# A change to a kernel

A Trainium2 kernel in raw Bass. Each change is traced through the code before it is run; then its result is given, and at the end why.

## The inputs

From the reference program:

~~~python
D_MODEL = 1024
BATCH = 1
SEQ = 256
DEPTH = 4
GRID_W = 64
CTX_LEN = 256
N_MIXERS = 3
D_FF = 4 * D_MODEL
RMS_EPS = 1e-6
ROPE_BASE = 10000.0
Q_BLOCK = 128
FOURIER_GROUPS = 4
DIFF_HEADS = D_MODEL // 128
DIFF_HEAD_DIM = D_MODEL // (2 * DIFF_HEADS)
DIFF_V_DIM = 2 * DIFF_HEAD_DIM
MLA_HEADS = 16
MLA_NOPE_DIM = 64
MLA_ROPE_DIM = 32
MLA_V_DIM = 64
MLA_Q_RANK = 256
MLA_KV_RANK = 128
MLA_DOWN = MLA_Q_RANK + MLA_KV_RANK + MLA_ROPE_DIM
N_FOURIER = (DEPTH + 2) // 3
N_DIFF = (DEPTH + 1) // 3
N_MLA = DEPTH // 3
DEPTH_2 = 1
N_META = 16
MIX_WIDTH = D_MODEL
POOL_WIDTH = MIX_WIDTH // 2
POOL_WINDOWS = (2, 4, 8, 16)
N_POOL_GROUPS = 4
POOL_GROUP = POOL_WIDTH // N_POOL_GROUPS
GLA_HEADS = 4
GLA_VDIM = MIX_WIDTH - POOL_WIDTH
GLA_HEAD_V = GLA_VDIM // GLA_HEADS
GLA_KDIM = GLA_VDIM // 2
GLA_HEAD_K = GLA_KDIM // GLA_HEADS
GATE_RANK = 16
GATE_NORMALIZER = 16.0
CHUNK = 64
N_GROUPS = 4
EXPERTS_PER_GROUP = 4
N_EXPERTS = N_GROUPS * EXPERTS_PER_GROUP
EPS = 1e-6
def setup_inputs(seed=0):
    out = dict(first_inputs(seed))
    for name, value in second_inputs(seed + 1).items():
        if name != "x":
            out[name + "_2"] = value
    return out
def setup_inputs(seed=0):
    import zlib
    import numpy as np
    out = dict(_drawn_inputs(seed))
    spreads = {}
    factors = {'diff_lambda_q1': 7.6,
     'diff_subln_g': 3.131,
     'mla_q_norm_g': 8.0,
     'mla_kv_norm_g': 8.0,
     'b_router_group_2': 21.829,
     'b_router_expert_2': 4.819}
    for name, (base, spread) in spreads.items():
        noise = np.random.default_rng([zlib.crc32(name.encode()), seed]).standard_normal(out[name].shape)
        drawn = base * np.exp(spread * noise) if base else spread * noise
        out[name] = __import__('jax').numpy.asarray(drawn.astype(out[name].dtype))
    for name, factor in factors.items():
        out[name] = (out[name] * factor).astype(out[name].dtype)
    return out
~~~

## The kernel

This version passes the check below. Parts that the changes do not touch are left out, as marked.

~~~python
from contextlib import ExitStack
import numpy as np
import concourse.bass as bass
from concourse import mybir
F32 = mybir.dt.float32
F32R = mybir.dt.float32r
ACT = mybir.ActivationFunctionType
ALU = mybir.AluOpType
AX = mybir.AxisListType
P = 128
D = 1024
KT = D // P
LAT = 256
CTX = 256
TOK = LAT + CTX
# ... lines 16 to 24 left out
HEADS = 8
HALF = 64
O_BATCH = 4
MLA_HEADS = 16
NOPE, ROPE = 64, 32
QD = NOPE + ROPE
Q_RANK, KV_RANK = 256, 128
GLA_HEADS = 4
CHUNK = 64
EXPERTS = 16
RING = 4
RAW = 4
AHEAD = RING - 1
BANKS = 4
ATTENTION_BANKS = {"diff": (4, 5, 6, 7), "mla": (5, 6, 7)}
PANEL = KT * P
VEC_ROWS = {}
# ... lines 42 to 55 left out
class Plan:
    def __init__(self):
        self.tiles = []
        self.aux = []
        self.loaded = [0] * RAW
        self.at = {}
        self.units = []
        self.panels = []
    def phase(self, name, units=(), tiles=(), aux=(), frees=()):
        self.at[name] = {"unit": len(self.units), "panel": len(self.panels), "tile": len(self.tiles), "aux": len(self.aux)}
        k = 0
        first = len(self.panels)
        self.panels += [None] * len(frees)
        for panels, dmas in units:
# ... lines 70 to 73 left out
            for place, panel in enumerate(panels):
                free = frees[panel]
                if isinstance(free, int):
                    free = ("tile_done", len(self.tiles) + free + 1)
                self.panels[first + panel] = (len(self.units), place, free)
                k += 1
            self.units.append((first + max(panels) + 1, slot, self.loaded[slot]))
        assert k == len(frees)
        self.tiles += tiles
        self.aux += aux
AUX_AT = {}
def diff_aux():
    tiles = []
# ... lines 87 to 100 stand in the diff
        if h >= O_BATCH:
# ... lines 102 to 109 stand in the diff
    def add(what, h, i, signal, value):
        AUX_AT["mla", what, h, i] = len(tiles)
        tiles.append((signal, value))
    for turn in range(MLA_HEADS + 2):
        h = turn - 1
        for i in range(2):
            if h >= 1:
                add("turn_p", h - 1, i, "mla_pt_lo", 2 * (h - 1) + i + 1)
            if 0 <= h < MLA_HEADS:
                add("score", h, i, "mla_exp", 2 * h + i + 1)
        if turn < MLA_HEADS:
            add("turn_v", turn, 0, "mla_v_lo", turn + 1)
    return tiles
# ... lines 123 to 128 left out
def signals(name, first, n):
    return [(name, first + i + 1) for i in range(n)]
X_AT = {"four0": 0, "mlp0": 8, "diffo": 40, "mlp1": 48, "mlao": 80, "mlp2": 88, "four3": 120,
        "mlp3": 128, "wout": 160, "moe": 168}
def mlp_tiles(layer):
    tiles = []
# ... lines 135 to 163 left out
PLAN = make_plan()
# ... lines 165 to 176 left out
NORM_AT = {name: i for i, (name, _, _) in enumerate(NORMS)}
# ... lines 178 to 184 left out
def build_program(nc, a, out):
    ctx = ExitStack()
    sems = {}
    def s(name):
        if name not in sems:
            sems[name] = ctx.enter_context(nc.semaphore(name))
        return sems[name]
    with ctx:
        base = 16512
        at = {}
# ... lines 195 to 205 left out
        H_hi = sb("h_hi", [P, KT, TOK], F32R)
        H_lo = sb("h_lo", [P, KT, TOK], F32R)
        G_hi = sb("g_hi", [P, KT, TOK], F32R)
        G_lo = sb("g_lo", [P, KT, TOK], F32R)
        x_rows = sb("x_rows", [P, 4, D], over=at["g_hi"])
        W_hi = [sb(f"w_hi{r}", [P, PANEL], F32R) for r in range(RING)]
        W_lo = [sb(f"w_lo{r}", [P, PANEL], F32R) for r in range(RING)]
        w_raw = [sb(f"w_raw{r}", [P, KT, 2, P]) for r in range(RAW)]
        ident = sb("ident", [P, P])
        ones = sb("ones", [P, P])
        eps = sb("eps", [P, 1])
# ... lines 217 to 222 left out
        subln = sb("subln", [P, 1])
# ... lines 224 to 242 left out
        q_f = sb("q_f", [P, TOK])
        k_f = sb("k_f", [P, TOK])
        v_f = q_f
        q_hi, q_lo = sb("q_hi", [P, TOK], F32R), sb("q_lo", [P, TOK], F32R)
        k_hi, k_lo = sb("k_hi", [P, TOK], F32R), sb("k_lo", [P, TOK], F32R)
        v_hi, v_lo = sb("v_hi", [P, 4, P], F32R), sb("v_lo", [P, 4, P], F32R)
        p_raw = [[sb(f"p_raw{r}{j}", [P, TOK]) for j in range(2)] for r in range(2)]
        p_all = sb("p_all", [P, 2 * TOK + 2 * CTX])
        pt_hi, pt_lo = sb("pt_hi", [P, 6, LAT], F32R), sb("pt_lo", [P, 6, LAT], F32R)
# ... lines 252 to 255 left out
        o_rows, o_g = norm_buf[:O_BATCH], norm_buf[4]
        o_sum = sb("o_sum", [P, 4 * HEADS], over=at["lam_in"])
        o_inv = sb("o_inv", [P, 4 * HEADS], over=at["lam_prod"])
        squares = p_raw[0][0]
# ... lines 260 to 339 left out
        psum = [ctx.enter_context(nc.psum_tensor(f"bank{b}", [P, 512], F32)) for b in range(8)]
        bank = psum[:BANKS]
# ... lines 342 to 348 left out
        def vcols(name, first=0, n=None):
# ... lines 350 to 354 left out
        def attention_tile(phase, what, h, i=0):
            n, ring = AUX_AT[phase, what, h, i], ATTENTION_BANKS[phase]
            return PLAN.at[phase]["aux"] + n + 1, psum[ring[n % len(ring)]]
# ... lines 358 to 527 left out
        def _(act):
            def split_hi(n, i=None, tiles=0, raws=0):
                if isinstance(i, int):
                    n, i = n + i * MLP_TILES, None
                unit, place, _ = PLAN.panels[n]
                _, slot, value = PLAN.units[unit]
                act.wait_ge(s(f"raw_in{slot}"), later(value, i, raws))
                if n >= RING:
                    name, freed = PLAN.panels[n - RING][2]
                    act.wait_ge(s(name), later(freed, i, tiles))
                act.activation(W_hi[n % RING][:, :].rearrange("p (k c) -> p k c", c=P),
                               w_raw[slot][:, :, place, :], ACT.Copy).then_inc(s("w_hi"), 1)
# ... lines 540 to 597 left out
                        act.wait_ge(s("tile_done"), t + 1)
# ... lines 599 to 605 left out
                        act.wait_ge(s("tile_done"), t + 1)
# ... lines 607 to 611 left out
                p0, t0 = at0["panel"], at0["tile"]
# ... lines 613 to 621 left out
                            act.wait_ge(s("tile_done"), later(t0 + j + 1, b, MLP_TILES))
# ... lines 623 to 635 left out
            act.wait_ge(s("tile_done"), 1)
            act.activation(vec[:, 0, 0:VEC_COUNT[0]], bank[0][:, 0:VEC_COUNT[0]], ACT.Copy).then_inc(s("vec"), 1)
            act.wait_ge(s("vec"), 1)
            act.activation(silu_t[:, :, :], vcols("c", 0, 16).rearrange("p (s k) -> p s k", s=2),
                           ACT.Exp, scale=-1.0).then_inc(s("silu_exp"), 1)
            t0 = PLAN.at["xin"]["tile"]
            for k in range(KT):
                act.wait_ge(s("tile_done"), t0 + k + 1)
                act.activation(X[:, k, :], bank[(t0 + k) % BANKS][:, :], ACT.Copy).then_inc(s("x_cols"), 1)
            t0 = PLAN.at["vecs"]["tile"]
            act.wait_ge(s("tile_done"), t0 + 1)
# ... lines 647 to 664 left out
            def exps(h, tiles):
                def scaled(qt):
                    n = TOK if qt < 2 else CTX
                    act.wait_ge(s("z_mix"), 4 * h + qt + 1)
                    act.activation(p_raw[qt % 2][1][:, 0:n], p_raw[qt % 2][1][:, 0:n], ACT.Identity,
                                   scale=z_mix[:, 2 * qt + 1:2 * qt + 2]).then_inc(s("p_scaled"), 1)
                for qt in tiles:
                    n = TOK if qt < 2 else CTX
                    for j in range(2):
                        i = 2 * qt + j
                        act.wait_ge(s("neg_max"), 8 * h + i + 1)
                        if 4 * h + qt >= 2:
                            act.wait_ge(s("p_mix"), 4 * h + qt - 1)
                        _, ps = attention_tile("diff", "score", h, i)
                        act.activation(p_raw[qt % 2][j][:, 0:n], ps[:, 0:n], ACT.Exp,
                                       bias=neg_max[:, i:i + 1], accum_out=z[:, i:i + 1]).then_inc(s("p_exp"), 1)
                    if qt > tiles[0]:
                        scaled(qt - 1)
                scaled(tiles[-1])
            def diff_attention():
                t0, p0 = PLAN.at["diff"]["tile"], PLAN.at["diff"]["panel"]
                def take(turn, j, dst, scale=1.0):
                    t = t0 + 3 * turn + j
                    act.wait_ge(s("tile_done"), t + 1)
                    if j == 2:
                        act.wait_ge(s("qk_lo"), 2 * turn + 1)
# ... lines 691 to 753 stand in the diff
            mod_norm("mlp1", 1, TOK)
            mlp(1, TOK, True, ("mix2", TOK))
            def down_outputs():
                t0, p0 = PLAN.at["mlad"]["tile"], PLAN.at["mlad"]["panel"]
                rotary = slice(HALF, HALF + ROPE)
                def take(j, dst):
                    b = bank[(t0 + j) % BANKS]
                    act.wait_ge(s("tile_done"), t0 + j + 1)
                    src = b[:, 0:LAT] if j < 2 else b[:, :] if j == 2 else b[rotary, :]
                    act.activation(dst, src, ACT.Copy).then_inc(s("down_out"), 1)
                split_hi(p0 + AHEAD)
                for j, dst in enumerate((cq_f[:, 0, :], cq_f[:, 1, :], ckv_f[:, :])):
                    take(j, dst)
                act.wait_ge(s("down_out"), 3)
                act.activation(norm_buf[0][:, :], cq_f[:, :, :].rearrange("p a b -> p (a b)"), ACT.Square).then_inc(s("down_sq"), 1)
                act.activation(norm_buf[1][:, :], ckv_f[:, :], ACT.Square).then_inc(s("down_sq"), 1)
                act.wait_ge(s("down_sum"), 1)
                act.activation(norm_buf[2][:, 0:LAT], pv_ps[:, 0:LAT], ACT.Sqrt, bias=eps[:, 0:1],
                               scale=1.0 / Q_RANK).then_inc(s("down_root"), 1)
                act.wait_ge(s("down_sum"), 2)
                act.activation(norm_buf[3][:, :], sum_ps[:, :], ACT.Sqrt, bias=eps[:, 0:1],
                               scale=1.0 / KV_RANK).then_inc(s("down_root"), 1)
# ... lines 776 to 778 left out
                for k in range(2):
                    ins = act.activation(cq_f[:, k, :], norm_buf[4][:, k * LAT:(k + 1) * LAT], ACT.Identity,
                                         scale=vcol("mla_q_norm_g", k))
# ... lines 782 to 786 left out
                act.activation(ckv_f[:, :], norm_buf[5][:, :], ACT.Identity,
                               scale=vcol("mla_kv_norm_g")).then_inc(s("down_g"), 1)
# ... lines 789 to 792 left out
            def mla_attention():
                t0, p0 = PLAN.at["mla"]["tile"], PLAN.at["mla"]["panel"]
                split_after = {0: [3], 3: [4], 7: [5, 6], 11: [], 15: [7]}
                for turn in range(MLA_HEADS + 2):
                    h = turn - 1
                    if h >= 1:
                        for i in range(2):
                            done, ps = attention_tile("mla", "turn_p", h - 1, i)
                            act.wait_ge(s("aux_done"), done)
                            act.activation(mpt_hi[:, 2 * i:2 * i + 2, :].rearrange("p a b -> p (a b)"), ps[:, :],
                                           ACT.Copy).then_inc(s("mla_pt_hi"), 1)
                    for i in range(2):
                        if 0 <= h < MLA_HEADS:
                            _, ps = attention_tile("mla", "score", h, i)
# ... lines 807 to 809 left out
                            act.activation(mp_raw[i][:, :], ps[:, :], ACT.Exp, bias=m_max[:, i:i + 1],
                                           accum_out=m_z[:, i:i + 1]).then_inc(s("mla_exp"), 1)
                        if turn < MLA_HEADS and i == 0:
                            t = t0 + 2 * turn
                            act.wait_ge(s("tile_done"), t + 1)
                            if turn:
                                act.wait_ge(s("mla_q_lo"), turn)
                            act.activation(mq_f[0:QD, :], bank[t % BANKS][0:QD, 0:LAT], ACT.Copy,
                                           scale=QD ** -0.5).then_inc(s("mla_qkv"), 1)
                    if turn < MLA_HEADS:
                        act.wait_ge(s("tile_done"), t + 2)
# ... lines 821 to 833 left out
                    if turn < MLA_HEADS:
                        j = turn % 2
                        done, ps = attention_tile("mla", "turn_v", turn)
# ... lines 837 to 854 left out
            act.wait_ge(s("tile_done"), PLAN.at["meta"]["tile"] + 1)
# ... lines 856 to 860 left out
            for k in range(KT):
                done = KT * NORM_AT["final"] + k + 1
# ... lines 863 to 876 left out
                    act.wait_ge(s("tile_done"), t0 + i + 1)
# ... lines 878 to 910 left out
                    ps = mix_tile("turn_v", i)
# ... lines 912 to 932 left out
                    ps = mix_tile("score", i)
# ... lines 934 to 1003 left out
        def _(pe):
            def split_product(dst, w_hi, w_lo, r_hi, r_lo, start, stop):
                pe.matmul(dst, w_hi, r_hi, start=start, stop=False)
                pe.matmul(dst, w_hi, r_lo, start=False, stop=False)
                return pe.matmul(dst, w_lo, r_hi, start=False, stop=stop)
            def wait_bank(t, i=None, step=KT):
                if t >= BANKS:
                    name, value = PLAN.tiles[t - BANKS]
                    pe.wait_ge(s(name), later(value, i, step))
            def panel_product(n, t, r_hi, r_lo, c, i=None, ready=None, rows=P):
                if isinstance(i, int):
                    n, t, i = n + i * MLP_TILES, t + i * MLP_TILES, None
                pe.wait_ge(s("panel_ready"), later(n + 1, i, MLP_TILES))
                wait_bank(t, i)
                dst = bank[t % BANKS][0:rows, 0:c.stop - c.start]
                for k in range(KT):
                    if ready:
                        ready(k)
                    w = slice(k * P, k * P + rows)
                    ins = split_product(dst, W_hi[n % RING][:, w], W_lo[n % RING][:, w], r_hi[:, k, c],
                                        r_lo[:, k, c], k == 0, k == KT - 1)
                ins.then_inc(s("tile_done"), 1)
# ... lines 1026 to 1038 left out
                            ins.then_inc(s("tile_done"), 1)
# ... lines 1040 to 1062 left out
            def fourier(name, streams, norm_name):
# ... lines 1064 to 1070 left out
                            pe.wait_ge(s("tile_done"), t - tt - (n_tok + 2))
# ... lines 1072 to 1076 left out
                        ins.then_inc(s("tile_done"), 1)
# ... lines 1078 to 1093 left out
                        ins.then_inc(s("tile_done"), 1)
# ... lines 1095 to 1097 left out
                for m in range(KT):
                    n = PLAN.at[name]["panel"] + m
                    panel_product(n, t + m, H_hi, H_lo, slice(0, streams * LAT),
                                  ready=lambda k: pe.wait_ge(s("four_lo"), f0 + (n_tok + 2) * (k // 2) + n_tok + k % 2 + 1))
            def mlp(layer, n_cols, with_mod):
                at0 = PLAN.at[f"mlp{layer}"]
                p0, t0 = at0["panel"], at0["tile"]
                h0 = KT * BLOCKS * layer
                ready = h_ready(f"mlp{layer}")
# ... lines 1107 to 1133 left out
            pe.transpose(bank[0][:, 0:VEC_COUNT[0]], vec_rows[0:VEC_COUNT[0], 0, :],
                         ident[0:VEC_COUNT[0], 0:VEC_COUNT[0]]).then_inc(s("tile_done"), 1)
# ... lines 1136 to 1140 left out
            for k in range(KT):
# ... lines 1142 to 1145 left out
                ins.then_inc(s("tile_done"), 1)
# ... lines 1147 to 1154 left out
            ins.then_inc(s("tile_done"), 1)
# ... lines 1156 to 1158 left out
            pe.matmul(bank[(t0 + 1) % BANKS][:, 0:2], ones[0:1, :], lam_row[:, 0:2], start=True, stop=True).then_inc(s("tile_done"), 1)
# ... lines 1160 to 1166 left out
            mlp(0, TOK, True)
            def take_aux(phase, what, h, i=0):
                n, banks = AUX_AT[phase, what, h, i], len(ATTENTION_BANKS[phase])
                if n >= banks:
                    name, value = PLAN.aux[PLAN.at[phase]["aux"] + n - banks]
                    pe.wait_ge(s(name), value)
                return attention_tile(phase, what, h, i)[1]
            def diff_attention():
# ... lines 1175 to 1239 stand in the diff
                for m in range(2, KT):
# ... lines 1241 to 1247 stand in the diff
                first_products([p0, p0 + 1, p0 + 2], t0, H_hi, H_lo, [slice(0, LAT), slice(0, LAT), slice(0, TOK)],
                               h_ready("mix2"))
                pe.wait_ge(s("down_sq"), 1)
                for k in range(2):
                    ins = pe.matmul(pv_ps[:, 0:LAT], ones[:, :], norm_buf[0][:, k * LAT:(k + 1) * LAT], start=(k == 0), stop=(k == 1))
                ins.then_inc(s("down_sum"), 1)
                pe.wait_ge(s("down_sq"), 2)
                pe.matmul(sum_ps[:, :], ones[:, :], norm_buf[1][:, :], start=True, stop=True).then_inc(s("down_sum"), 1)
                panel_product(p0 + 3, t0 + 3, H_hi, H_lo, slice(0, TOK), rows=QD)
            def mla_attention():
                t0, p0 = PLAN.at["mla"]["tile"], PLAN.at["mla"]["panel"]
                pe.wait_ge(s("mv_zero"), 1)
                for turn in range(MLA_HEADS + 2):
                    h = turn - 1
                    for i in range(2):
                        if h >= 1:
                            pe.wait_ge(s("mla_mix"), 2 * h)
                            dst = take_aux("mla", "turn_p", h - 1, i)
# ... lines 1266 to 1269 left out
                            ins.then_inc(s("aux_done"), 1)
                        if 0 <= h < MLA_HEADS:
# ... lines 1272 to 1275 left out
                            split_product(dst[:, :], mq_hi[0:QD, q], mq_lo[0:QD, q], mk_hi[0:QD, :], mk_lo[0:QD, :],
                                          True, True).then_inc(s("aux_done"), 1)
                    if turn < MLA_HEADS:
                        t = t0 + 2 * turn
                        n = p0 + [0, 1, 4, 5][turn // 4]
                        pe.wait_ge(s("panel_ready"), n + 1)
# ... lines 1282 to 1287 left out
                        ins.then_inc(s("tile_done"), 1)
                        n = p0 + 2 + turn // 8
                        pe.wait_ge(s("panel_ready"), n + 1)
# ... lines 1291 to 1293 left out
                        split_product(bank[(t + 1) % BANKS][:, :], W_hi[n % RING][:, w], W_lo[n % RING][:, w], ckv_hi[:, :],
                                      ckv_lo[:, :], True, True).then_inc(s("tile_done"), 1)
# ... lines 1296 to 1327 left out
            ins.then_inc(s("tile_done"), 1)
# ... lines 1329 to 1336 left out
            def done(ins):
# ... lines 1338 to 1347 left out
                    ps = mix_tile("turn_v", h)
# ... lines 1349 to 1352 left out
                ps = mix_tile("turn_v", 4)
# ... lines 1354 to 1374 left out
                    ps = mix_tile("score", i)
# ... lines 1376 to 1511 left out
        def _(dve):
# ... lines 1513 to 1518 left out
            def split_lo_at(n, i=None):
                if isinstance(i, int):
                    n, i = n + i * MLP_TILES, None
                dve.wait_ge(s("w_hi"), later(n + 1, i, MLP_TILES))
                split_lo(n)
# ... lines 1524 to 1574 left out
                dve.wait_ge(s("tile_done"), later(t + 1, i, MLP_TILES))
# ... lines 1576 to 1627 left out
            def mlp(layer, streams, with_mod, next_norm):
                at0 = PLAN.at[f"mlp{layer}"]
                p0, t0 = at0["panel"], at0["tile"]
# ... lines 1631 to 1633 left out
                def lo(j, b):
# ... lines 1635 to 1673 left out
            dve.tensor_reduce(lam_row[:, 0:2], lam_prod[:, :, :], AX.X, ALU.add).then_inc(s("lam"), 1)
# ... lines 1675 to 1678 left out
            dve.wait_ge(s("tile_done"), PLAN.at["vecs"]["tile"] + 2)
            dve.tensor_copy(lam_col[:, :], bank[(PLAN.at["vecs"]["tile"] + 1) % BANKS][:, 0:2]).then_inc(s("lam_col"), 1)
            dve.wait_ge(s("dft_hi"), 1)
            dve.tensor_tensor(dft_lo[:, :, :], dft[:, :, :], dft_hi[:, :, :].bitcast(F32), ALU.subtract).then_inc(s("dft_lo"), 1)
# ... lines 1683 to 1692 left out
            def mixes(h, tiles):
                def mix(qt):
                    n = TOK if qt < 2 else CTX
                    pair = slice(2 * qt, 2 * qt + 2)
                    dve.wait_ge(s("p_exp"), 8 * h + 2 * qt + 2)
                    dve.reciprocal(z_inv[:, pair], z[:, pair]).then_inc(s("z_inv"), 1)
                    dve.wait_ge(s("z_inv"), 4 * h + qt + 1)
                    dve.tensor_tensor(z_mix[:, pair], z_inv[:, pair], lam_col[:, :], ALU.mult).then_inc(s("z_mix"), 1)
                    dve.wait_ge(s("p_scaled"), 4 * h + qt + 1)
                    first = qt * TOK if qt < 2 else 2 * TOK + (qt - 2) * CTX
                    dve.scalar_tensor_tensor(p_all[:, first:first + n], p_raw[qt % 2][0][:, 0:n],
                                             z_mix[:, 2 * qt:2 * qt + 1], p_raw[qt % 2][1][:, 0:n], ALU.mult,
                                             ALU.add).then_inc(s("p_mix"), 1)
                for qt in tiles:
                    n = TOK if qt < 2 else CTX
                    for j in range(2):
                        done, ps = attention_tile("diff", "score", h, 2 * qt + j)
                        dve.wait_ge(s("aux_done"), done)
                        dve.tensor_reduce(neg_max[:, 2 * qt + j:2 * qt + j + 1], ps[:, 0:n], AX.X, ALU.max,
                                          negate=True).then_inc(s("neg_max"), 1)
                    if qt > tiles[0]:
                        mix(qt - 1)
                mix(tiles[-1])
            swap16 = [i ^ 16 for i in range(32)]
            def diff_attention():
                p0 = PLAN.at["diff"]["panel"]
                def rotate_latents(turn, j, f):
                    dve.wait_ge(s("qkv"), 3 * turn + j + 1)
                    r = 2 * turn + j
                    if r:
                        dve.wait_ge(s("roped"), r)
                    dve.stream_shuffle(turned, f[:, 0:LAT], swap16).then_inc(s("rope_step"), 1)
                    dve.tensor_tensor(straight, f[:, 0:LAT], rope[:, 0, :], ALU.mult)
                    dve.wait_ge(s("rope_step"), 2 * r + 1)
                    dve.tensor_tensor(turned, turned, rope[:, 1, :], ALU.mult).then_inc(s("rope_step"), 1)
                    dve.wait_ge(s("rope_step"), 2 * r + 2)
                    dve.tensor_tensor(f[:, 0:LAT], straight, turned, ALU.add).then_inc(s("roped"), 1)
                def scale_output(h):
# ... lines 1731 to 1780 stand in the diff
                    add_gated(m, PLAN.at[name]["tile"] + m, 0, layer, 2 * KT, streams)
                    if m:
                        add_square(f"mlp{layer}", streams * LAT, m - 1)
                add_square(f"mlp{layer}", streams * LAT, KT - 1)
            dve.tensor_scalar(subln[:, :], vcol("diff_subln_g"), 1.0 - LAM_INIT, None, ALU.mult)
            norm_rest("mix1", TOK)
            dve.wait_ge(s("rope_in"), 16)
            diff_attention()
            output_added("diffo", 1, 2)
            norm_rest("mlp1", TOK)
            mlp(1, 2, True, ("mix2", TOK))
            def down_outputs():
                p0 = PLAN.at["mlad"]["panel"]
                rotary = slice(HALF, HALF + ROPE)
                split_lo_at(p0 + AHEAD)
                dve.wait_ge(s("down_root"), 1)
                dve.reciprocal(norm_buf[2][:, 0:LAT], norm_buf[2][:, 0:LAT]).then_inc(s("down_inv"), 1)
# ... lines 1798 to 1802 left out
                dve.reciprocal(norm_buf[3][:, :], norm_buf[3][:, :]).then_inc(s("down_inv"), 1)
# ... lines 1804 to 1806 left out
                dve.tensor_tensor(cq_lo[:, :, :], cq_f[:, :, :], cq_hi[:, :, :].bitcast(F32), ALU.subtract).then_inc(s("down_lo"), 1)
# ... lines 1808 to 1810 left out
                dve.tensor_tensor(ckv_lo[:, :], ckv_f[:, :], ckv_hi[:, :].bitcast(F32), ALU.subtract).then_inc(s("down_lo"), 1)
# ... lines 1812 to 1815 left out
                dve.tensor_tensor(mk_lo[rotary, :], kv_f[rotary, :], mk_hi[rotary, :].bitcast(F32),
                                  ALU.subtract).then_inc(s("mla_k_lo"), 1)
            swap8 = [i ^ 8 for i in range(32)]
            def rotate(x, rows, r, buf):
# ... lines 1820 to 1828 left out
                dve.tensor_tensor(x, m_straight[rows, 0:LAT], m_turned[rows, 0:LAT], ALU.add).then_inc(s("rope32_done"), 1)
            def mla_attention():
# ... lines 1831 to 1833 left out
                for turn in range(MLA_HEADS + 2):
                    h = turn - 1
                    on = 0 <= h < MLA_HEADS
                    for i in range(2):
                        if h >= 1:
                            _, ps = attention_tile("mla", "turn_p", h - 1, i)
# ... lines 1840 to 1843 left out
                        if on:
                            done, ps = attention_tile("mla", "score", h, i)
# ... lines 1846 to 1869 left out
                    if turn < MLA_HEADS:
                        j = turn % 2
                        half = slice(j * HALF, (j + 1) * HALF)
                        _, ps = attention_tile("mla", "turn_v", turn)
# ... lines 1874 to 1991 left out
                dve.wait_ge(s("tile_done"), t + 1)
# ... lines 1993 to 2106 left out
        turn = where[f // (2 * n_freq)] * inv_freq[f % n_freq][:, None]
# ... lines 2108 to 2122 left out
~~~

## The check

Each version is built for the chip and then run in the instruction-level simulator with its race detector on. The run must end, and the outputs must be finite and agree with the reference within bounds. A version can fail by a data race, a semaphore race, a deadlock, NaN or inf, wrong values, a read of memory that it has not written, or a refusal by the build. The simulator fills memory that was never written with NaN and refuses most reads of bytes that still belong to an earlier tile. The race detector takes semaphore waits and drains, with what follows from them, as order. Queue order serves between TensorE's matmuls and transposes, except in the row-tile case below; on another engine it does not order a compute instruction's write after an earlier compute instruction's read, whatever the distance. It also counts as data races, when nothing orders them, two engines on one PSUM bank and 32-partition quadrant, reads included; two matmuls from different row tiles of one tiling mode into one bank and quadrant; and two Pool instructions in which different Q7 cores both read or both write the same 16 partitions, the cores being counted from each operand's start partition. A wait on an engine's compute instruction covers its earlier compute instructions. Most reads of SBUF or PSUM bytes last written under another tensor's name are refused, padding included.

## Change 1, to the kernel above

~~~diff
--- before.py
+++ after.py
@@ -87,14 +87,11 @@
     def add(what, h, i, signal, value):
         AUX_AT["diff", what, h, i] = len(tiles)
         tiles.append((signal, value))
-    for turn in range(HEADS + 1 + O_BATCH):
+    for turn in range(HEADS):
         h = turn - 1
-        on = 0 <= h < HEADS
+        on = h >= 0
         if on:
-            for i in range(4):
-                add("score", h, i, "p_exp", 8 * h + i + 1)
-        if on:
-            for i in range(4, 8):
+            for i in range(8):
                 add("score", h, i, "p_exp", 8 * h + i + 1)
             for i in range(3):
                 add("turn_p", h, i, "pt_lo", 3 * h + i + 1)
@@ -102,8 +99,17 @@
             add("turn_o", h - O_BATCH, 0, "o_g", h - O_BATCH + 1)
         if on:
             add("pv", h, 0, "o_sq", h + 1)
-        if turn < HEADS:
-            add("turn_v", turn, 0, "v_lo", turn + 1)
+        add("turn_v", turn, 0, "v_lo", turn + 1)
+    last = HEADS - 1
+    for i in range(8):
+        add("score", last, i, "p_exp", 8 * last + i + 1)
+    add("turn_o", O_BATCH - 1, 0, "o_g", O_BATCH)
+    for i in range(3):
+        add("turn_p", last, i, "pt_lo", 3 * last + i + 1)
+    for h in range(O_BATCH, last):
+        add("turn_o", h, 0, "o_g", h + 1)
+    add("pv", last, 0, "o_sq", last + 1)
+    add("turn_o", last, 0, "o_g", last + 1)
     return tiles
 def mla_aux():
     tiles = []
@@ -691,63 +697,76 @@
                     elif turn:
                         act.wait_ge(s("qk_lo"), 2 * turn - 1 + j)
                     act.activation(dst[:, :], bank[t % BANKS][:, :], ACT.Copy, scale=scale).then_inc(s("qkv"), 1)
-                for turn in range(HEADS + 1 + O_BATCH):
+                def turn_weights(h):
+                    for i in range(3):
+                        done, ps = attention_tile("diff", "turn_p", h, i)
+                        act.wait_ge(s("aux_done"), done)
+                        act.activation(pt_hi[:, 2 * i:2 * i + 2, :].rearrange("p a b -> p (a b)"), ps[:, :],
+                                       ACT.Copy).then_inc(s("pt_hi"), 1)
+                def output_roots(first, n):
+                    c = slice(4 * first, 4 * (first + n))
+                    act.wait_ge(s("o_sq"), first + n)
+                    act.activation(o_inv[:, c], o_sum[:, c], ACT.Sqrt, bias=eps[:, 0:1],
+                                   scale=1.0 / P).then_inc(s("o_root"), 1)
+                def head_output(h):
+                    done, ps = attention_tile("diff", "turn_o", h)
+                    act.wait_ge(s("aux_done"), done)
+                    if h:
+                        act.wait_ge(s("o_lo"), h)
+                    act.activation(o_g[:, :], ps[:, :], ACT.Identity, scale=subln[:, 0:1]).then_inc(s("o_g"), 1)
+                    act.wait_ge(s("o_g"), h + 1)
+                    act.activation(G_hi[:, h, :], o_g[:, :], ACT.Copy).then_inc(s("o_hi"), 1)
+                def head_rows(h):
+                    done, ps = attention_tile("diff", "pv", h)
+                    act.wait_ge(s("aux_done"), done)
+                    act.activation(o_rows[h % O_BATCH][:, :], ps[:, :], ACT.Copy)
+                    if h:
+                        act.wait_ge(s("o_sq"), h)
+                    for tt in range(4):
+                        c = slice(tt * P, (tt + 1) * P)
+                        ins = act.activation(squares[:, c], ps[:, c], ACT.Square,
+                                             accum_out=o_sum[:, 4 * h + tt:4 * h + tt + 1])
+                    ins.then_inc(s("o_sq"), 1)
+                for turn in range(HEADS):
                     h = turn - 1
-                    on = 0 <= h < HEADS
+                    on = h >= 0
                     ready = h - O_BATCH
-                    if turn < HEADS:
-                        split_hi(p0 + 3 * turn + AHEAD)
+                    split_hi(p0 + 3 * turn + AHEAD)
                     if on:
                         exps(h, (0, 1))
-                    if turn < HEADS:
-                        take(turn, 0, q_f, HALF ** -0.5)
+                    take(turn, 0, q_f, HALF ** -0.5)
                     if on:
                         exps(h, (2, 3))
-                    if turn < HEADS:
-                        split_hi(p0 + 3 * turn + 1 + AHEAD)
-                        take(turn, 1, k_f)
+                    split_hi(p0 + 3 * turn + 1 + AHEAD)
+                    take(turn, 1, k_f)
                     if on:
-                        for i in range(3):
-                            done, ps = attention_tile("diff", "turn_p", h, i)
-                            act.wait_ge(s("aux_done"), done)
-                            act.activation(pt_hi[:, 2 * i:2 * i + 2, :].rearrange("p a b -> p (a b)"), ps[:, :],
-                                           ACT.Copy).then_inc(s("pt_hi"), 1)
-                    if turn < HEADS:
-                        for j, (dst, src) in enumerate(((q_hi, q_f), (k_hi, k_f))):
-                            act.wait_ge(s("roped"), 2 * turn + j + 1)
-                            act.activation(dst[:, :], src[:, :], ACT.Copy).then_inc(s("qk_hi"), 1)
-                        split_hi(p0 + 3 * turn + 2 + AHEAD)
-                    if ready >= 0 and ready % O_BATCH == 0:
-                        c = slice(4 * ready, 4 * (ready + O_BATCH))
-                        act.wait_ge(s("o_sq"), h)
-                        act.activation(o_inv[:, c], o_sum[:, c], ACT.Sqrt, bias=eps[:, 0:1],
-                                       scale=1.0 / P).then_inc(s("o_root"), 1)
-                    if turn < HEADS:
-                        take(turn, 2, v_f)
+                        turn_weights(h)
+                    for j, (dst, src) in enumerate(((q_hi, q_f), (k_hi, k_f))):
+                        act.wait_ge(s("roped"), 2 * turn + j + 1)
+                        act.activation(dst[:, :], src[:, :], ACT.Copy).then_inc(s("qk_hi"), 1)
+                    split_hi(p0 + 3 * turn + 2 + AHEAD)
+                    if ready == 0:
+                        output_roots(0, O_BATCH)
+                    take(turn, 2, v_f)
                     if ready >= 0:
-                        done, ps = attention_tile("diff", "turn_o", ready)
-                        act.wait_ge(s("aux_done"), done)
-                        if ready:
-                            act.wait_ge(s("o_lo"), ready)
-                        act.activation(o_g[:, :], ps[:, :], ACT.Identity, scale=subln[:, 0:1]).then_inc(s("o_g"), 1)
-                        act.wait_ge(s("o_g"), ready + 1)
-                        act.activation(G_hi[:, ready, :], o_g[:, :], ACT.Copy).then_inc(s("o_hi"), 1)
+                        head_output(ready)
                     if on:
-                        done, ps = attention_tile("diff", "pv", h)
-                        act.wait_ge(s("aux_done"), done)
-                        act.activation(o_rows[h % O_BATCH][:, :], ps[:, :], ACT.Copy)
-                        if h:
-                            act.wait_ge(s("o_sq"), h)
-                        for tt in range(4):
-                            c = slice(tt * P, (tt + 1) * P)
-                            ins = act.activation(squares[:, c], ps[:, c], ACT.Square,
-                                                 accum_out=o_sum[:, 4 * h + tt:4 * h + tt + 1])
-                        ins.then_inc(s("o_sq"), 1)
-                    if turn < HEADS:
-                        done, ps = attention_tile("diff", "turn_v", turn)
-                        act.wait_ge(s("aux_done"), done)
-                        act.activation(v_hi[:, :, :].rearrange("p a b -> p (a b)"), ps[:, :],
-                                       ACT.Copy).then_inc(s("v_hi"), 1)
+                        head_rows(h)
+                    done, ps = attention_tile("diff", "turn_v", turn)
+                    act.wait_ge(s("aux_done"), done)
+                    act.activation(v_hi[:, :, :].rearrange("p a b -> p (a b)"), ps[:, :],
+                                   ACT.Copy).then_inc(s("v_hi"), 1)
+                last = HEADS - 1
+                exps(last, (0, 1))
+                exps(last, (2, 3))
+                head_output(O_BATCH - 1)
+                output_roots(O_BATCH, last - O_BATCH)
+                turn_weights(last)
+                for h in range(O_BATCH, last):
+                    head_output(h)
+                head_rows(last)
+                output_roots(last, 1)
+                head_output(last)
             mod_norm("mix1", 1, TOK)
             diff_attention()
             output_splits("diffo", "mlp1", TOK)
@@ -1175,65 +1194,99 @@
                 t0, p0 = PLAN.at["diff"]["tile"], PLAN.at["diff"]["panel"]
                 full = slice(0, TOK)
                 def scores(h, tiles):
-                    for i in tiles:
-                        qt, j = i // 2, i % 2
-                        dst = take_aux("diff", "score", h, i)
-                        half = slice(j * HALF, (j + 1) * HALF)
+                    for qt in tiles:
+                        dst = [take_aux("diff", "score", h, 2 * qt + j) for j in range(2)]
                         keys = full if qt < 2 else slice(LAT, TOK)
+                        n = keys.stop - keys.start
                         q = slice(qt * P, (qt + 1) * P)
-                        split_product(dst[:, 0:keys.stop - keys.start], q_hi[half, q], q_lo[half, q], k_hi[half, keys],
-                                      k_lo[half, keys], True, True).then_inc(s("aux_done"), 1)
-                for turn in range(HEADS + 1 + O_BATCH):
+                        for r, (lhs, rhs) in enumerate(((q_hi, k_hi), (q_hi, k_lo), (q_lo, k_hi))):
+                            for j in range(2):
+                                half = slice(j * HALF, (j + 1) * HALF)
+                                ins = pe.matmul(dst[j][:, 0:n], lhs[half, q], rhs[half, keys], start=(r == 0), stop=(r == 2))
+                                if r == 2:
+                                    ins.then_inc(s("aux_done"), 1)
+                def turn_weights(h):
+                    pe.wait_ge(s("p_mix"), 4 * h + 4)
+                    for i in range(3):
+                        dst = take_aux("diff", "turn_p", h, i)
+                        for j in range(2):
+                            for q in range(2):
+                                key = q * TOK + (2 * i + j) * P if i < 2 else 2 * TOK + q * CTX + j * P
+                                ins = pe.transpose(dst[:, j * LAT + q * P:j * LAT + (q + 1) * P],
+                                                   p_all[:, key:key + P], ident[:, :])
+                        ins.then_inc(s("aux_done"), 1)
+                def turn_output(h):
+                    dst = take_aux("diff", "turn_o", h)
+                    pe.wait_ge(s("o_scaled"), h + 1)
+                    for tt in range(4):
+                        c = slice(tt * P, (tt + 1) * P)
+                        ins = pe.transpose(dst[:, c], o_rows[h % O_BATCH][:, c], ident[:, :])
+                    ins.then_inc(s("aux_done"), 1)
+                def weighted_values(h):
+                    dst = take_aux("diff", "pv", h)
+                    pe.wait_ge(s("v_lo"), h + 1)
+                    pe.wait_ge(s("pt_lo"), 3 * h + 3)
+                    for tt in range(4):
+                        q = slice(tt % 2 * P, (tt % 2 + 1) * P)
+                        keys = [(kt, kt) for kt in range(4)] if tt < 2 else [(4, 2), (5, 3)]
+                        for i, (kp, kv) in enumerate(keys):
+                            ins = split_product(dst[:, tt * P:(tt + 1) * P], pt_hi[:, kp, q], pt_lo[:, kp, q],
+                                                v_hi[:, kv, :], v_lo[:, kv, :], i == 0, i == len(keys) - 1)
+                    ins.then_inc(s("aux_done"), 1)
+                for turn in range(HEADS):
                     h = turn - 1
-                    on = 0 <= h < HEADS
+                    on = h >= 0
                     ready = h - O_BATCH
                     if on:
                         pe.wait_ge(s("qk_lo"), 2 * h + 2)
-                        scores(h, range(4))
-                    if turn == 0:
+                        scores(h, range(2))
+                        panel_product(p0 + 3 * turn, t0 + 3 * turn, H_hi, H_lo, full)
+                        scores(h, range(2, 4))
+                        panel_product(p0 + 3 * turn + 1, t0 + 3 * turn + 1, H_hi, H_lo, full)
+                        turn_weights(h)
+                    else:
                         first_products([p0, p0 + 1], t0, H_hi, H_lo, full, h_ready("mix1"))
-                    elif turn < HEADS:
-                        panel_product(p0 + 3 * turn, t0 + 3 * turn, H_hi, H_lo, full)
+                    panel_product(p0 + 3 * turn + 2, t0 + 3 * turn + 2, H_hi, H_lo, full)
+                    if ready >= 0:
+                        turn_output(ready)
                     if on:
-                        scores(h, range(4, 8))
-                    if 0 < turn < HEADS:
-                        panel_product(p0 + 3 * turn + 1, t0 + 3 * turn + 1, H_hi, H_lo, full)
-                    if on:
-                        pe.wait_ge(s("p_mix"), 4 * h + 4)
-                        for i in range(3):
-                            dst = take_aux("diff", "turn_p", h, i)
-                            for j in range(2):
-                                for q in range(2):
-                                    key = q * TOK + (2 * i + j) * P if i < 2 else 2 * TOK + q * CTX + j * P
-                                    ins = pe.transpose(dst[:, j * LAT + q * P:j * LAT + (q + 1) * P],
-                                                       p_all[:, key:key + P], ident[:, :])
-                            ins.then_inc(s("aux_done"), 1)
-                    if turn < HEADS:
-                        panel_product(p0 + 3 * turn + 2, t0 + 3 * turn + 2, H_hi, H_lo, full)
-                    if ready >= 0:
-                        dst = take_aux("diff", "turn_o", ready)
-                        pe.wait_ge(s("o_scaled"), ready + 1)
-                        for tt in range(4):
-                            c = slice(tt * P, (tt + 1) * P)
-                            ins = pe.transpose(dst[:, c], o_rows[ready % O_BATCH][:, c], ident[:, :])
-                        ins.then_inc(s("aux_done"), 1)
-                    if on:
-                        dst = take_aux("diff", "pv", h)
-                        pe.wait_ge(s("v_lo"), h + 1)
-                        pe.wait_ge(s("pt_lo"), 3 * h + 3)
-                        for tt in range(4):
-                            q = slice(tt % 2 * P, (tt % 2 + 1) * P)
-                            keys = [(kt, kt) for kt in range(4)] if tt < 2 else [(4, 2), (5, 3)]
-                            for i, (kp, kv) in enumerate(keys):
-                                ins = split_product(dst[:, tt * P:(tt + 1) * P], pt_hi[:, kp, q], pt_lo[:, kp, q],
-                                                    v_hi[:, kv, :], v_lo[:, kv, :], i == 0, i == len(keys) - 1)
-                        ins.then_inc(s("aux_done"), 1)
-                    if turn < HEADS:
-                        dst = take_aux("diff", "turn_v", turn)
-                        pe.wait_ge(s("qkv"), 3 * turn + 3)
-                        for tt in range(4):
-                            ins = pe.transpose(dst[:, tt * P:(tt + 1) * P], v_f[:, tt * P:(tt + 1) * P], ident[:, :])
-                        ins.then_inc(s("aux_done"), 1)
+                        weighted_values(h)
+                    dst = take_aux("diff", "turn_v", turn)
+                    pe.wait_ge(s("qkv"), 3 * turn + 3)
+                    for tt in range(4):
+                        ins = pe.transpose(dst[:, tt * P:(tt + 1) * P], v_f[:, tt * P:(tt + 1) * P], ident[:, :])
+                    ins.then_inc(s("aux_done"), 1)
+                po, to = PLAN.at["diffo"]["panel"], PLAN.at["diffo"]["tile"]
+                def out_products(h):
+                    pe.wait_ge(s("o_lo"), h + 1)
+                    w = slice(h * P, (h + 1) * P)
+                    for m in range(3):
+                        if h == 0:
+                            pe.wait_ge(s("panel_ready"), po + m + 1)
+                            wait_bank(to + m)
+                        r = (po + m) % RING
+                        ins = split_product(bank[(to + m) % BANKS][:, :], W_hi[r][:, w], W_lo[r][:, w], G_hi[:, h, :],
+                                            G_lo[:, h, :], h == 0, h == HEADS - 1)
+                        if h == HEADS - 1:
+                            ins.then_inc(s("tile_done"), 1)
+                last = HEADS - 1
+                pe.wait_ge(s("qk_lo"), 2 * last + 2)
+                scores(last, range(2))
+                scores(last, range(2, 4))
+                turn_output(O_BATCH - 1)
+                for h in range(O_BATCH - 1):
+                    out_products(h)
+                turn_weights(last)
+                out_products(O_BATCH - 1)
+                for h in range(O_BATCH, last):
+                    turn_output(h)
+                weighted_values(last)
+                for h in range(O_BATCH, last):
+                    out_products(h)
+                turn_output(last)
+                out_products(last)
+                for m in range(3, KT):
+                    panel_product(po + m, to + m, G_hi, G_lo, full)
             def output_product(name, signal, c):
                 p0, t0 = PLAN.at[name]["panel"], PLAN.at[name]["tile"]
                 first_products([p0, p0 + 1], t0, G_hi, G_lo, c, lambda k: pe.wait_ge(s(signal), k + 1))
@@ -1241,7 +1294,6 @@
                     panel_product(p0 + m, t0 + m, G_hi, G_lo, c)
             norm_sum("mix1", TOK)
             diff_attention()
-            output_product("diffo", "o_lo", slice(0, TOK))
             mlp(1, TOK, True)
             def down_products():
                 t0, p0 = PLAN.at["mlad"]["tile"], PLAN.at["mlad"]["panel"]
@@ -1731,50 +1783,63 @@
                     rows = o_rows[h % O_BATCH][:, :].rearrange("p (t c) -> p t c", c=P)
                     inv = o_inv[:, 4 * h:4 * h + 4].rearrange("p (t o) -> p t o", o=1).to_broadcast([P, 4, P])
                     dve.tensor_tensor(rows, rows, inv, ALU.mult).then_inc(s("o_scaled"), 1)
-                for turn in range(HEADS + 1 + O_BATCH):
+                def turned_lo(h, i):
+                    _, ps = attention_tile("diff", "turn_p", h, i)
+                    dve.wait_ge(s("pt_hi"), 3 * h + i + 1)
+                    dve.tensor_tensor(pt_lo[:, 2 * i:2 * i + 2, :].rearrange("p a b -> p (a b)"), ps[:, :],
+                                      pt_hi[:, 2 * i:2 * i + 2, :].rearrange("p a b -> p (a b)").bitcast(F32),
+                                      ALU.subtract).then_inc(s("pt_lo"), 1)
+                def invert_outputs(first, n, batch):
+                    c = slice(4 * first, 4 * (first + n))
+                    dve.wait_ge(s("o_root"), batch + 1)
+                    dve.reciprocal(o_inv[:, c], o_inv[:, c]).then_inc(s("o_inv"), 1)
+                    dve.wait_ge(s("o_inv"), batch + 1)
+                def output_lo(h):
+                    dve.wait_ge(s("o_hi"), h + 1)
+                    dve.tensor_tensor(G_lo[:, h, :], o_g[:, :], G_hi[:, h, :].bitcast(F32),
+                                      ALU.subtract).then_inc(s("o_lo"), 1)
+                for turn in range(HEADS):
                     h = turn - 1
-                    on = 0 <= h < HEADS
+                    on = h >= 0
                     ready = h - O_BATCH
-                    if turn < HEADS:
-                        split_lo_at(p0 + 3 * turn + AHEAD)
+                    split_lo_at(p0 + 3 * turn + AHEAD)
                     if on:
                         mixes(h, (0, 1))
-                    if on:
                         mixes(h, (2, 3))
-                    if turn < HEADS:
-                        rotate_latents(turn, 0, q_f)
-                        split_lo_at(p0 + 3 * turn + 1 + AHEAD)
-                        rotate_latents(turn, 1, k_f)
+                    rotate_latents(turn, 0, q_f)
+                    split_lo_at(p0 + 3 * turn + 1 + AHEAD)
+                    rotate_latents(turn, 1, k_f)
                     if on:
                         for i in range(3):
-                            _, ps = attention_tile("diff", "turn_p", h, i)
-                            dve.wait_ge(s("pt_hi"), 3 * h + i + 1)
-                            dve.tensor_tensor(pt_lo[:, 2 * i:2 * i + 2, :].rearrange("p a b -> p (a b)"), ps[:, :],
-                                              pt_hi[:, 2 * i:2 * i + 2, :].rearrange("p a b -> p (a b)").bitcast(F32),
-                                              ALU.subtract).then_inc(s("pt_lo"), 1)
-                    if turn < HEADS:
-                        for j, (lo, hi, f) in enumerate(((q_lo, q_hi, q_f), (k_lo, k_hi, k_f))):
-                            dve.wait_ge(s("qk_hi"), 2 * turn + j + 1)
-                            dve.tensor_tensor(lo[:, :], f[:, :], hi[:, :].bitcast(F32), ALU.subtract).then_inc(s("qk_lo"), 1)
-                        split_lo_at(p0 + 3 * turn + 2 + AHEAD)
-                    if ready >= 0 and ready % O_BATCH == 0:
-                        batch = ready // O_BATCH
-                        c = slice(4 * ready, 4 * (ready + O_BATCH))
-                        dve.wait_ge(s("o_root"), batch + 1)
-                        dve.reciprocal(o_inv[:, c], o_inv[:, c]).then_inc(s("o_inv"), 1)
-                        dve.wait_ge(s("o_inv"), batch + 1)
+                            turned_lo(h, i)
+                    for j, (lo, hi, f) in enumerate(((q_lo, q_hi, q_f), (k_lo, k_hi, k_f))):
+                        dve.wait_ge(s("qk_hi"), 2 * turn + j + 1)
+                        dve.tensor_tensor(lo[:, :], f[:, :], hi[:, :].bitcast(F32), ALU.subtract).then_inc(s("qk_lo"), 1)
+                    split_lo_at(p0 + 3 * turn + 2 + AHEAD)
+                    if ready == 0:
+                        invert_outputs(0, O_BATCH, 0)
                         for i in range(O_BATCH):
-                            scale_output(ready + i)
+                            scale_output(i)
                     if ready >= 0:
-                        dve.wait_ge(s("o_hi"), ready + 1)
-                        dve.tensor_tensor(G_lo[:, ready, :], o_g[:, :], G_hi[:, ready, :].bitcast(F32),
-                                          ALU.subtract).then_inc(s("o_lo"), 1)
-                    if turn < HEADS:
-                        _, ps = attention_tile("diff", "turn_v", turn)
-                        dve.wait_ge(s("v_hi"), turn + 1)
-                        dve.tensor_tensor(v_lo[:, :, :].rearrange("p a b -> p (a b)"), ps[:, :],
-                                          v_hi[:, :, :].rearrange("p a b -> p (a b)").bitcast(F32),
-                                          ALU.subtract).then_inc(s("v_lo"), 1)
+                        output_lo(ready)
+                    _, ps = attention_tile("diff", "turn_v", turn)
+                    dve.wait_ge(s("v_hi"), turn + 1)
+                    dve.tensor_tensor(v_lo[:, :, :].rearrange("p a b -> p (a b)"), ps[:, :],
+                                      v_hi[:, :, :].rearrange("p a b -> p (a b)").bitcast(F32),
+                                      ALU.subtract).then_inc(s("v_lo"), 1)
+                last = HEADS - 1
+                mixes(last, (0, 1))
+                mixes(last, (2, 3))
+                output_lo(O_BATCH - 1)
+                invert_outputs(O_BATCH, last - O_BATCH, 1)
+                for i in range(last - O_BATCH):
+                    scale_output(O_BATCH + i)
+                    turned_lo(last, i)
+                for h in range(O_BATCH, last):
+                    output_lo(h)
+                invert_outputs(last, 1, 2)
+                scale_output(last)
+                output_lo(last)
             def output_added(name, layer, streams):
                 for m in range(KT):
                     split_lo_at(PLAN.at[name]["panel"] + m + AHEAD)
~~~

### Trace

1. The hunks in order.
 - `diff_aux`: loop cut to 8 turns, then a hand-written tail (scores 7, turn_o 3, turn_p 7, turn_o 4..6, pv 7, turn_o 7).
 - ACT: helpers `turn_weights`, `output_roots`, `head_output`, `head_rows`, and a tail; touches pt_hi, o_inv, o_sum, o_g, G_hi, o_rows, squares.
 - PE: `scores` alternates the two halves over two banks; a tail follows with `out_products` on banks (to+m)%4, m 0..2.
 - PE main: `output_product("diffo", ...)` removed.
 - DVE: helpers and a tail; touches pt_lo, o_inv, o_rows, G_lo.

2. Aux numbering. Turn 0 adds one entry. Turns 1..7 add 8+3+1+1 = 13 each, and turns 5..7 one turn_o more: 1+91+3 = 95. The tail is scores 95..102, turn_o3 103, turn_p 104..106, turn_o4..6 107..109, pv7 110, turn_o7 111. The total is 112, as 8·14 was before, so the mla base is unchanged. PE issues scores, `turn_output(O_BATCH - 1)`, `turn_weights(last)`, `turn_output` 4..6, `weighted_values(last)`, `turn_output(last)`: the same order. In the loop, scores, turn_p, turn_o, pv, turn_v also agree. `aux_done` therefore means tile n for every reader.

3. Do the paired scores collide? `dst` takes n and n+1, hence different banks of 4..7. The halves start at partitions 0 and 64, so they are different row tiles, but never in one bank at once. Scores i and i+4 share both bank and half. When the 13 entries of a turn put the other half on a bank, `take_aux` waits on the reader of n-4, which itself waited on `aux_done`. The operands come as hi·hi, hi·lo, lo·hi, with start on r == 0 and stop on r == 2: the former sum. `aux_done` rises for j=0, then j=1; the Trainium skill's TensorE page has matmuls completing in program order. No shared bank is found.

4. Does taking both banks before writing either make a cycle? Scores 99 and 100 wait for tiles 95 and 96, p_exp 57 and 58. ACT needs neg_max for these, and DVE needs only aux_done of 95 and 96. The first exps wait for p_mix 27 and 28, both from head 6. The wait never falls on the pair being written. Score 98 waits v_lo 8 from turn 7.

5. Tail releases on PE. 103 waits p_exp 61 and o_scaled 4 (set in turn 5). 104..106 wait p_exp 62..64, and `turn_weights` waits p_mix 32, which ACT `exps` and DVE `mixes` give without PE. 107 waits o_g 4; 108, 109, 110 wait pt_lo 22, 23, 24; 111 waits o_g 5.

6. Could ACT and DVE close a ring there? ACT: `head_output(3)` needs aux 103 and o_lo 3, both available. `output_roots(4, 3)` needs o_sq 7, set in turn 7. `turn_weights(7)` needs PE past `out_products(0..2)`, which need o_lo 1..3. DVE: output_lo(3), o_root 2, scale 4, pt_hi 22, then scale 5, pt_hi 23, scale 6, pt_hi 24. PE gets o_scaled 5..7 and pt_lo in that order. ACT `head_output(4..6)` needs o_lo 4..6, each from the preceding DVE `output_lo`. `head_rows(7)` needs pv, issued before `out_products(4)`. DVE then needs o_root 3, ACT gives it, o_scaled 8 releases `turn_output(7)`, and o_lo 8 releases `out_products(7)`. The tail drains.

7. Are o_rows overwritten too soon? head_rows(4), (5), (6) follow head_output(0), (1), (2), whose aux wait covers the PE read. head_rows(7) writes o_rows[3] after head_output(3). DVE scaling of o_rows[0..2] follows o_root 2, issued after head_rows(6), and a wait covers earlier ACT instructions. The scale columns are o_inv[16:28] and then [28:32], both filled by `output_roots` before the reciprocal. `batch` 1 and 2 match the second and third o_root and o_inv increments.

8. Squares lie over p_raw[0][0]. head_rows(7) writes them while DVE mix 2 of head 7 may read that buffer? ACT waits pv's aux_done; PE earlier passed p_mix 32. Ordered. pt_hi of head 7 is rewritten after ACT waited pv 6 in head_rows(6), and pt_lo after pt_hi. v_hi and v_lo of head 7 have no later writer in this phase. o_g is rewritten only after `o_lo` h, which followed o_hi, so both the DVE read and ACT's own read are over.

9. `out_products` bank and panel. There are 24 diff panels and tiles, so po = p0+24. Turn 7 splits p0+24, p0+25, p0+26 = po..po+2, all ready before the tail with no further ACT work. These use three distinct ring slots. wait_bank(to+m) checks diff tiles 20..22, released by earlier takes; those PLAN entries are left out, but the tile numbering is untouched. The three groups occupy three different banks. Only h == 0 starts and h == 7 stops, so none clears another's bits: the PSUM page of the Trainium skill makes the cleared region one bank by the written quadrants. G_hi[:, h] and G_lo[:, h] are guarded by o_lo h+1.

10. After the removal of `output_product`, its waits are replaced by panel_ready po+m+1, wait_bank and o_lo h+1. tile_done rises once for m = 0, 1, 2 in that order, then panels 3..7 follow: eight tiles, as before. Panel po+3 takes the slot of p0+23, free since tile 23. ACT reaches `output_splits` after head_output(7), while PE needs for that only aux work and `out_products` on panels po..po+2, which turn 7 split, so no ring. po+4 waits for the tile of panel po, which does not need it.

11. Could the next phase catch a bank or norm_buf still in use? PE passed o_lo 8, which follows ACT's o_g 8 and o_hi 8 and all earlier reads of banks 4..7. DVE residual work follows tile_done for `to`, after turn_output(7) read o_rows[3]. The inside of `output_splits` and `mlp` is left out, but these waits already stand before their new inputs.

12. No new allocation and no new operand kind appear; every helper receives buffers that its engine already used. The riskiest new access is `head_rows(last)` writing o_rows[3] and squares, closed by head_output(3)'s aux wait and the pv wait. Forecast: the version passes; remaining doubt lies in the omitted plan lines for diffo.

Verdict before the run: it passes the check (chance of passing: 88 in 100).

### Result

The version passed the check.

## Why change 1 passed

A near version deadlocked:

~~~text
DeadlockException: Deadlock detected!
simulate(): machine quiescent with 29 timeline(s) still parked — deadlock:
  core 0 I-1273: parked on SemWait { wait: SyncWait { sync_type: semaphore, id: 122, ant_name: Some("mla_k_hi"), wait_mode: sem_ge_imm, wait_value: Some(1), wait_reg: None }, receive_overhead_ns: 35 }
  core 0 I-18386: parked on SemWait { wait: SyncWait { sync_type: semaphore, id: 165, ant_name: Some("o_hi"), wait_mode: sem_ge_imm, wait_value: Some(4), wait_reg: None }, receive_overhead_ns: 7 }
[cut]
~~~

From that version to this one:

~~~diff
--- before.py
+++ after.py
@@ -759,6 +759,6 @@
                 last = HEADS - 1
                 exps(last, (0, 1))
+                exps(last, (2, 3))
                 head_output(O_BATCH - 1)
-                exps(last, (2, 3))
                 output_roots(O_BATCH, last - O_BATCH)
                 turn_weights(last)
@@ -1830,6 +1830,6 @@
                 last = HEADS - 1
                 mixes(last, (0, 1))
+                mixes(last, (2, 3))
                 output_lo(O_BATCH - 1)
-                mixes(last, (2, 3))
                 invert_outputs(O_BATCH, last - O_BATCH, 1)
                 for i in range(last - O_BATCH):
~~~

The easiest place to break is the start of the tail. Aux tile 103, the transposes of `turn_output(O_BATCH - 1)`, falls on the bank of tile 99, score 4 of head 7. So `take_aux` makes PE wait for `p_exp` 61, which only `exps(last, (2, 3))` raises. What keeps it right is the placing of `exps(last, (2, 3))` before `head_output(O_BATCH - 1)`, and of `mixes(last, (2, 3))` before `output_lo(O_BATCH - 1)`. Scores 99 to 102 need only `p_exp` 57 to 60, so they finish, and ACT and DVE can work through them before 103 is wanted.

The near version reversed both pairs. ACT then stood in `head_output(3)`, waiting for `aux_done` of 103. PE waited for `p_exp` 61, which stood behind that wait on ACT. DVE stood in `output_lo(3)` at `dve.wait_ge(s("o_hi"), h + 1)`, which is the printed `o_hi` wait for 4. Moving only the ACT line would not help: its `exps` needs `neg_max` 61, behind that DVE wait (not run). The ACT and PE waits are cut from the message and are derived from the code. The `mla_k_hi` wait is likely a bystander of a later phase. The deciding rule, bank reuse through `PLAN.aux`, comes from the code.

On a chip. No chip run of this version is shown, and a pass in the simulator leaves that open.

The trace in hindsight. The forecast was right. Steps 2, 5 and 6 carry it: 103 needs `p_exp` 61, and the tail drains. Step 6 calls aux 103 available without naming the order `exps(last, (2, 3))` then `head_output(3)` on which that rests, and step 12 ranks `head_rows(last)` as riskiest instead.

Step 5 is false in "which ACT `exps` and DVE `mixes` give without PE": `p_mix` 32 needs `neg_max` 57 to 64, each behind `aux_done` of PE's scores 95 to 102. Those are issued earlier, so no ring follows.

Steps 9, 10 and 11 rested partly on left-out lines: the diff and diffo plan entries, `output_splits` and the mlp body. The pass settles these for the simulator.

To carry over. When a loop of a bank-rotating attention phase is unrolled into a hand-written tail, take each aux tile's release from as many tiles back as the phase has banks (four here, three in `mla`) and check that the engine raising it does so before its own wait for that tile, and that the engines feeding it do too.
